# A change to a kernel

A Trainium2 kernel in raw Bass. Each change is traced through the code before it is run; then its result is given, and at the end why.

## The inputs

From the reference program:

~~~python
D_MODEL = 1024
BATCH = 1
SEQ = 128
DEPTH = 1
DEC_BATCH = 1
DEC_SEQ = 512
PAST_LEN = 128
GRID_W = 64
EPS = 1e-6
MLA_HEADS = 8
MLA_NOPE = 64
MLA_ROPE = 32
MLA_V = 64
Q_LORA = 256
KV_LORA = 128
ROPE_BASE = 10000.0
ATTN_BLOCK = 128
RET_HEADS = 4
RET_DK = 128
RET_DV = 128
RET_CHUNK = 64
MIX_A = MLA_HEADS * MLA_V
MIX_B = RET_HEADS * RET_DV
IN_SIZES = (Q_LORA, KV_LORA, MLA_ROPE, RET_HEADS * RET_DK, RET_HEADS * RET_DK, MIX_B, MIX_B, D_MODEL, D_MODEL)
D_IN = Q_LORA + KV_LORA + MLA_ROPE + 2 * RET_HEADS * RET_DK + 2 * MIX_B + 2 * D_MODEL
PEER_HEADS = 8
PEER_DQ = 256
N_KEYS = 128
N_EXPERTS = N_KEYS * N_KEYS
PEER_TOPK = 16
PEER_BLOCK = 128
kernel_name = 'hybrid_mla_retention_peer_diffusion_step'
~~~

The reference program's inputs, by name, type and shape:

~~~text
x_prompt: float32 [1, 128, 1024]
x_sample: float32 [1, 512, 1024]
c: float32 [1, 1024]
cache_ckv: float32 [1, 1, 128, 128]
cache_krope: float32 [1, 1, 128, 32]
state_ret_fwd: float32 [1, 1, 4, 128, 128]
state_ret_bwd: float32 [1, 1, 4, 128, 128]
c_ctx: float32 [1024]
w_mod: float32 [1, 1024, 6144]
b_mod: float32 [1, 6144]
norm_mix: float32 [1, 1024]
norm_ffn: float32 [1, 1024]
norm_final: float32 [1024]
w_in: float32 [1, 1024, 4512]
q_norm: float32 [1, 256]
kv_norm: float32 [1, 128]
w_uq: float32 [1, 256, 768]
w_ukv: float32 [1, 128, 1024]
ret_logit_fwd: float32 [1, 4]
ret_logit_bwd: float32 [1, 4]
ret_gn: float32 [1, 512]
w_up_a: float32 [1, 512, 1024]
w_up_b: float32 [1, 512, 1024]
w_o: float32 [1, 1024, 1024]
peer_wq: float32 [1, 1024, 2048]
peer_keys1: float32 [1, 8, 128, 128]
peer_keys2: float32 [1, 8, 128, 128]
peer_u: float32 [1, 16384, 1024]
peer_v: float32 [1, 16384, 1024]
~~~

## The kernel

This version passes the check below. Parts that the changes do not touch are left out, as marked.

~~~python
from contextlib import ExitStack
import numpy as np
import concourse.bass as bass
from concourse import mybir
F32 = mybir.dt.float32
U32 = mybir.dt.uint32
F16 = mybir.dt.float16
BF16 = mybir.dt.bfloat16
ACT = mybir.ActivationFunctionType
ALU = mybir.AluOpType
AX = mybir.AxisListType
P = 128
# ... lines 13 to 15 left out
N = NCTX + NLAT
NT = N // P
# ... lines 18 to 21 left out
HEADS, NOPE, ROPE, VD = 8, 64, 32, 64
QK = NOPE + ROPE
ATT_SCALE = QK ** -0.5
RH, DK = 4, 128
# ... lines 26 to 32 left out
M_CQ, M_CKV, M_KR, M_RQ, M_RK, M_RV, M_RG, M_GATE, M_END = 0, 2, 3, 4, 8, 12, 16, 20, 36
# ... lines 34 to 38 left out
GATE_UP = 2.0 ** 14
# ... lines 40 to 60 left out
    def __init__(self, eng, sem, n=0):
        self.eng, self.sem, self.n = eng, sem, n
# ... lines 63 to 66 left out
def build(nc, a, outs):
    y_prompt, y_sample, new_ckv, new_kr, new_sf, new_sb = outs
    gates_d = nc.dram_tensor("gates_scratch", (16, P, N), F32, kind="Internal").ap()
    scores_d = nc.dram_tensor("scores_scratch", (NT, P, 16 * NK), F32, kind="Internal").ap()
    x2_d = nc.dram_tensor("x2_scratch", (NT, P, D), F32, kind="Internal").ap()
    act_d = nc.dram_tensor("act_scratch", (NK, P, NLAT), F32, kind="Internal").ap()
    wgt_d = nc.dram_tensor("wgt_scratch", (P, NLAT // WB, NK * WB), F32, kind="Internal").ap()
    with ExitStack() as top:
# ... lines 75 to 89 left out
        Q_UP, Q_U = M_END // 4, M_END // 4 + KC
        def two_power(link, total, tmp, inv, scale):
            link(nc.vector.tensor_scalar(tmp.bitcast(U32), total.bitcast(U32), 1, 0x3F800000,
                                         ALU.logical_shift_right, ALU.bitwise_and))
            link(nc.vector.tensor_scalar(inv, tmp, 2.0 ** 50, 2.0 ** -70, ALU.mult, ALU.max))
            return nc.vector.reciprocal(scale, inv)
# ... lines 96 to 100 left out
        class Linear:
            def __init__(self, ctx, tag, w_dram):
                self.tag, self.w, self.ps, self.total_ps = tag, w_dram, None, None
# ... lines 104 to 115 left out
            def sem(self, what, b):
                return s(f"{self.tag}_{what}{b}")
            @staticmethod
            def scales(q):
                return {Q_UP: (1, 2), Q_UP + 1: (1, 2), Q_UP + 2: (3,), Q_UP + 3: (3,)}.get(q, (0,)) if isinstance(q, int) else (0,)
            def inverses(self, q):
                return sum(len(self.scales(i)) for i in range(q)) if isinstance(q, int) else q + 2
            def load(self, sp, q, b):
                sp.wait_ge(self.sem("split", b), q)
                sp.dma_start(self.raw[b][:, :, :].rearrange("p k m -> p (k m)"),
                             self.w[bass.ds(4 * q + b, 1)].rearrange("o p m -> p (o m)")
                             ).then_inc(self.sem("loaded", b), 16)
            def square(self, act, q, b):
                act.wait_ge(self.sem("loaded", b), 16 * q + 16)
                act.wait_ge(self.sem("total", b // 2), q)
                act.wait_ge(self.sem("square", (b + 3) % 4), q + (b > 0))
                nc.scalar.activation(self.junk[:], self.raw[b][:], ACT.Square, accum_out=self.ssq[:, b:b + 1]
                                     ).then_inc(self.sem("square", b), 1)
            def total(self, pe, q, g):
                pe.wait_ge(self.sem("square", 2 * g), q + 1)
                pe.wait_ge(self.sem("square", 2 * g + 1), q + 1)
                pe.wait_ge(self.sem("scaled", 1 - g), q + g)
                nc.tensor.matmul(self.total_ps[:, 2 * g:2 * g + 2], ones[:], self.ssq[:, 2 * g:2 * g + 2],
                                 start=True, stop=True).then_inc(self.sem("total", g), 1)
            def scale(self, dve, q, g):
                c = slice(2 * g, 2 * g + 2)
                dve.wait_ge(self.sem("total", g), q + 1)
                for b in (2 * g, 2 * g + 1):
                    dve.wait_ge(self.sem("split", b), q)
                    dve.wait_ge(self.sem("inverse", b), self.inverses(q))
                link = Chain(dve, self.sem("chain", g), 2 * q)
                two_power(link, self.total_ps[:, c], self.tmp[:, c], self.inv[:, c], self.wsc[:, c]
                          ).then_inc(self.sem("scaled", g), 1)
            def inverse(self, dve, q, b):
                dve.wait_ge(self.sem("scaled", b // 2), q + 1)
# ... lines 151 to 154 left out
            def inverse_act(self, act, q, b):
                act.wait_ge(self.sem("scaled", b // 2), q + 1)
                nc.scalar.activation(self.out_inv[:, 0, b:b + 1], self.inv[:, b:b + 1], ACT.Copy, scale=hinv[:, 0:1]
                                     ).then_inc(self.sem("inverse", b), 1)
            def head(self, act, q, b):
                act.wait_ge(self.sem("scaled", b // 2), q + 1)
                act.wait_ge(self.sem("product", b), q)
                nc.scalar.activation(self.hi[b][:], self.raw[b][:], ACT.Copy, scale=self.wsc[:, b:b + 1]
                                     ).then_inc(self.sem("head", b), 1)
            def rest(self, dve, q, b):
                dve.wait_ge(self.sem("scaled", b // 2), q + 1)
                dve.wait_ge(self.sem("head", b), q + 1)
                nc.vector.scalar_tensor_tensor(out=self.lo[b][:], in0=self.raw[b][:], scalar=self.wsc[:, b:b + 1],
                                               in1=self.hi[b][:], op0=ALU.mult, op1=ALU.subtract
                                               ).then_inc(self.sem("split", b), 1)
# ... lines 170 to 203 left out
            def act_slab(self, act, q, b, left=2):
                if (to := self.ahead(q, b, 3, left)):
                    self.head(act, *to)
                if (to := self.ahead(q, b, 5, left)):
                    self.square(act, *to)
            def dve_before(self, dve, q, b, left=2, inverse=True):
                if b % 2 and (to := self.ahead(q, b, 3, left)):
                    self.scale(dve, to[0], to[1] // 2)
                if inverse and (to := self.ahead(q, b, 1, left)):
                    self.inverse(dve, *to)
            def dve_after(self, dve, q, b, left=2):
                if (to := self.ahead(q, b, 3, left)):
                    self.rest(dve, *to)
# ... lines 217 to 219 left out
            def pe_before(self, pe, q, b, left=2):
                if b % 2 and (to := self.ahead(q, b, 3, left)):
                    self.total(pe, to[0], to[1] // 2)
# ... lines 223 to 225 left out
        class Second:
            def __init__(self, ctx):
# ... lines 228 to 249 left out
                self.sum, self.tmp, self.inv, self.scale = (sb(ctx, f"vp_{n}", [P, 2, 2]) for n in ("sum", "tmp", "inv", "scale"))
                self.yinv = sb(ctx, "vp_yinv", [P, 2])
                self.total_ps = None
# ... lines 253 to 259 left out
            def load(self, sp, i, gp):
                sp.wait_ge(s(f"vp_v_split{gp}"), VG * i)
                sp.dma_start(self.v_raw[gp][:, :, :].rearrange("p c d -> p (c d)"),
                             a["v"][:, bass.ds((2 * i + gp) * VG * D, VG * D)]).then_inc(s(f"vp_ld_v{gp}"), 16)
                sp.wait_ge(s(f"vp_a_split{gp}"), VG * i)
                sp.dma_start(self.w_raw[gp][:, :, :], wgt_d[:, :, bass.ds((2 * i + gp) * VG * WB, VG * WB)]
                             ).then_inc(s(f"vp_ld_w{gp}"), 16)
                sp.dma_start(self.g_act[gp][:, :, :], act_d[bass.ds((2 * i + gp) * VG, VG)].rearrange("c p n -> p c n")
                             ).then_inc(s(f"vp_ld_a{gp}"), 16)
# ... lines 269 to 283 left out
            def heads_v(self, act, i, gp):
                act.wait_ge(s(f"vp_scaled{gp}"), i + 1)
                for c_ in range(VG):
                    nc.scalar.activation(self.v_hi[gp][:, c_, :], self.v_raw[gp][:, c_, :], ACT.Copy,
                                         scale=self.scale[:, gp, 0:1]).then_inc(s(f"vp_v_head{gp}"), 1)
            def heads_a(self, act, i, gp):
                act.wait_ge(s(f"vp_scaled{gp}"), i + 1)
                for c_ in range(VG):
                    nc.scalar.activation(self.a_hi[gp][:, c_, :], self.g_act[gp][:, c_, :], ACT.Copy,
                                         scale=self.scale[:, gp, 1:2]).then_inc(s(f"vp_a_head{gp}"), 1)
# ... lines 294 to 303 left out
            def total(self, pe, i, gp):
                pe.wait_ge(s(f"vp_sq{gp}"), 2 * i + 2)
                pe.wait_ge(s(f"vp_scaled{gp}"), i)
                nc.tensor.matmul(self.total_ps[:, gp, :], ones[:], self.sum[:, gp, :], start=True, stop=True
                                 ).then_inc(s(f"vp_total{gp}"), 1)
            def scales(self, dve, i, gp):
                link = Chain(dve, s(f"vp_chain{gp}"), 2 * i)
                dve.wait_ge(s(f"vp_total{gp}"), i + 1)
                two_power(link, self.total_ps[:, gp, :], self.tmp[:, gp, :], self.inv[:, gp, :], self.scale[:, gp, :]
# ... lines 313 to 316 left out
            def split_v(self, dve, i, gp, c_):
                dve.wait_ge(s(f"vp_v_head{gp}"), VG * i + c_ + 1)
                nc.vector.scalar_tensor_tensor(out=self.v_lo[gp][:, c_, :], in0=self.v_raw[gp][:, c_, :],
                                               scalar=self.scale[:, gp, 0:1], in1=self.v_hi[gp][:, c_, :],
                                               op0=ALU.mult, op1=ALU.subtract).then_inc(s(f"vp_v_split{gp}"), 1)
            def split_a(self, dve, i, gp, c_):
                dve.wait_ge(s(f"vp_a_head{gp}"), VG * i + c_ + 1)
                nc.vector.scalar_tensor_tensor(out=self.a_lo[gp][:, c_, :], in0=self.g_act[gp][:, c_, :],
                                               scalar=self.scale[:, gp, 1:2], in1=self.a_hi[gp][:, c_, :],
# ... lines 326 to 342 left out
        lin = Linear(hidden, "lin", a["w_all"])
        C_MIX, C_FFN, C_QN, C_KVN, C_GN, C_LOG = 0, 8, 16, 18, 19, 23
        with ExitStack() as mixer:
# ... lines 346 to 362 left out
            def norm_dve(dve, link, tag, ps, wrk, c_norm, m_shift, m_scale, k, total):
# ... lines 364 to 378 left out
                act_scale(dve, link, k, total, tag + "_scaled")
                split_dve(dve, tag, k)
            def total_pe(pe, tag, total, k, n):
                pe.wait_ge(s(tag + "_hsq"), n)
                nc.tensor.matmul(total, ones[:], hsum[:, k, 0:n], start=True, stop=True).then_inc(s(tag + "_total"), 1)
            def split_act(act, tag, k):
                act.wait_ge(s(tag + "_scaled"), 1)
                for kc in range(KC):
                    nc.scalar.activation(h_hi[:, kc, :], act_buf[:, kc, :], ACT.Copy, scale=hscale[:, k:k + 1]
# ... lines 388 to 404 left out
            with ExitStack() as keep:
# ... lines 406 to 416 left out
                with ExitStack() as c1:
# ... lines 418 to 442 left out
                    lin.ps, lin.total_ps = banks, ps_tot[:, :]
                    nq, gq = M_END // 4, M_GATE // 4
                    total = ps_n[:, 0, 400:400 + KC]
# ... lines 446 to 459 left out
                    def _(sp):
# ... lines 461 to 463 left out
                        for i in range(NMW):
# ... lines 465 to 469 left out
                            if i == 7:
                                for b in range(4):
                                    lin.load(sp, 0, b)
                        for b in range(3):
                            lin.load(sp, 1, b)
# ... lines 475 to 479 left out
                        def step(q):
                            for b in range(4):
                                lin.load(sp, q, b)
                        lin.load(sp, 1, 3)
# ... lines 484 to 488 left out
                    def _(act):
# ... lines 490 to 497 left out
                        for b in (0, 1):
                            lin.square(act, 0, b)
                        for b in (0, 1):
                            lin.head(act, 0, b)
                        for b in (2, 3):
                            lin.square(act, 0, b)
                        lin.head(act, 0, 2)
                        norm_act(act, "n1", 0)
                        lin.square(act, 1, 0)
# ... lines 507 to 540 left out
                        def slab(q, b, left):
                            lin.act_slab(act, q, b, left)
                            if q >= gq:
# ... lines 544 to 547 left out
                                nc.scalar.activation(halves(gate[b]), lin.out(b), ACT.Sigmoid,
                                                     scale=lin.out_inv[:, 0, b:b + 1]
# ... lines 550 to 555 left out
                    def _(dve):
                        link = Chain(dve, s("dve1"))
                        nc.vector.memset(csil, 0.0).then_inc(s("csil0"), 1)
                        for i in range(NMW):
# ... lines 560 to 567 left out
                            if i in (10, 13):
                                lin.scale(dve, 0, (i - 10) // 3)
                            if i in (11, 12, 14):
                                lin.rest(dve, 0, min(i - 11, 2))
# ... lines 572 to 576 left out
                        norm_dve(dve, link, "n1", None, None, C_MIX, 0, KC, 0, total)
# ... lines 578 to 680 left out
                    def _(pe):
# ... lines 682 to 690 left out
                        for i in range(NMW):
# ... lines 692 to 704 left out
                            if i in (10, 11):
                                lin.total(pe, 0, i - 10)
                        gather(NMW - 1)
                        total_pe(pe, "n1", total, 0, KC)
# ... lines 709 to 779 left out
                with ExitStack() as c2:
                    W = NLAT + 384
                    CTX, UNITS = 2, 2 + HEADS
# ... lines 783 to 787 left out
                    st_out = flat_p[:, 2 * N:2 * N + 2 * RH * DK].rearrange("p (g h d) -> p g h d", g=2, h=RH)
                    dmat = [b[:, :, :].rearrange("p k m -> p (k m)")[:, 0:W] for b in lin.raw]
                    steps = [lin.junk[:, :, :].rearrange("p k m -> p (k m)").bitcast(F32), sb(c2, "steps1", [P, NLAT])]
                    ksteps = sb(c2, "ksteps", [P, 2 * RH])
                    state = sb(c2, "state", [P, 2, RH, DK])
                    inv_e = ckv[:, 512:512 + P]
                    rv_tok = sb(c2, "rv_tok", [P, NT, 512])
# ... lines 795 to 806 left out
                    halfmax = flat_p[:, W:W + 8 * UNITS].rearrange("p (u k) -> p u k", k=8)
                    rowmax = flat_p[:, W + 8 * UNITS:W + 12 * UNITS].rearrange("p (u k) -> p u k", k=4)
# ... lines 809 to 811 left out
                    pr = pb(c2, "pr", [P, 512])
                    rs = pb(c2, "rs", [P, 512])
                    ry = pb(c2, "ry", [P, 512])
                    PIECES = RH * NT
                    def max_at(u, part=0):
                        return u if u < CTX else CTX + 8 * (u - CTX) + part
                    def key_at(u, k=0):
                        return u if u < CTX else CTX + 5 * (u - CTX) + k
                    def done(u):
                        return key_at(u + 1)
                    def ctx_heads(u):
                        return [u + 2 * i for i in range(4)]
                    def slots(body):
                        for u in range(CTX, UNITS):
                            for k in range(5):
                                body(u, k, 5 * (u - CTX - 1) + k)
                    def out_of(h_x, p):
# ... lines 829 to 834 stand in the diff
                        for dst, name in ((steps[0], "steps0"), (steps[1][:], "steps1"), (ksteps[:], "ksteps"), (state[:], "state"),
                                          (inv_e, "inv_k"), (rel[0], "rel0"), (msk[0], "msk0"),
                                          (rel[1], "rel1"), (msk[1], "msk1")):
                            sp.dma_start(dst, a[name]).then_inc(s("ret_ld"), 16)
# ... lines 839 to 844 stand in the diff
                        def negate(u):
                            act.wait_ge(s("rows"), u + 1)
                            if u < CTX:
                                dst = q_h[QK:QK + 1, u:HEADS:2, 0:NCTX]
                                src = pr[QK:QK + 1, :].rearrange("p (i n) -> p i n", i=4)
                            else:
                                dst, src = q_h[QK:QK + 1, u - CTX, NCTX:N], pr[QK:QK + 1, :]
                            nc.scalar.activation(dst, src, ACT.Copy, scale=-1.0).then_inc(s("qrow"), 1)
                        def exponent(u, k=0):
                            i = key_at(u, k)
                            act.wait_ge(s("s_mm"), i + 1)
                            if i >= 4:
                                act.wait_ge(s("a_mm"), i - 3)
                            nc.scalar.activation(p_t[i % 4][:], pa[i % 2][:], ACT.Exp, scale=ATT_SCALE
                                                 ).then_inc(s("exp"), 1)
                        def take(u):
                            p, g = u // 2, u % 2
                            act.wait_ge(s("a_mm"), done(u))
# ... lines 863 to 870 left out
                        def decays(h):
                            for g in (0, 1):
                                if h:
                                    act.wait_ge(s("dmat"), h)
                                nc.scalar.activation(dec[g], rel[g], ACT.Exp, scale=lg[:, RH * g + h:RH * g + h + 1]
                                                     ).then_inc(s("dec"), 1)
                        def query_decays(h):
                            for g in (0, 1):
                                if h:
                                    act.wait_ge(s("ret_st"), h)
                                nc.scalar.activation(qdec[g][:], steps[g][:, :], ACT.Exp,
                                                     scale=lg[:, RH * g + h:RH * g + h + 1]).then_inc(s("qexp"), 1)
                        for h in range(RH):
                            nc.scalar.activation(proj[:, M_RG + h, :], proj[:, M_RG + h, :], ACT.Silu).then_inc(s("silu_g"), 1)
                        act.wait_ge(s("lg_abs"), 1)
                        nc.scalar.activation(lgw[:, 1, :], lgw[:, 0, :], ACT.Exp, scale=-1.0).then_inc(s("lg_exp"), 1)
# ... lines 887 to 897 left out
                        def body(u, k, i):
# ... lines 899 to 904 left out
                            if k == 2 and u + 1 < UNITS:
                                negate(u + 1)
                            if u == CTX and k < 3:
                                decays(k + 1)
                            if i % NT == NT - 2 and i < PIECES - 2:
                                query_decays((i + 2) // NT)
                            h = u - CTX - 3
                            if k == 4 and 0 <= h < RH:
                                act.wait_ge(s("centred"), h + 1)
                                nc.scalar.activation(t, y_t[:, h, :], ACT.Square).then_inc(s("gn_sq"), 1)
                            h = u - CTX - 4
                            if k == 1 and 0 <= h < RH:
                                act.wait_ge(s(f"gn{h}_var"), 1)
                                nc.scalar.activation(root, var, ACT.Abs_reciprocal_sqrt).then_inc(s(f"gn{h}_root"), 1)
                            if k == 3 and 0 <= h < RH:
                                act.wait_ge(s("ret_out"), h + 1)
                                nc.scalar.activation(h_lo[:, RH + h, :].bitcast(BF16), y_t[:, h, :], ACT.Square,
# ... lines 922 to 929 stand in the diff
                                                 ).then_inc(s("ret_hi"), 1)
                        high(UNITS // 2 - 1)
                    @block.vector
                    def _(dve):
                        link = Chain(dve, s("dve2"))
                        V = nc.vector
                        x = cols[:, C_LOG:C_LOG + 8]
                        def maximum(u, part=0):
                            i = max_at(u, part)
                            dve.wait_ge(s("m_mm"), i + 1)
                            if u < CTX:
                                V.tensor_reduce(rowmax[:, u, :], pm[i % 2][:, :].rearrange("p (i n) -> p i n", i=4),
                                                AX.X, ALU.max).then_inc(s("m_read"), 1)
                            else:
# ... lines 944 to 961 left out
                        def turned(k):
                            dve.wait_ge(s("turned3"), k + 1)
                            dst = rv_tok[:, k, :] if k < NT else rk_tok
# ... lines 965 to 975 left out
                        def mask(i):
                            h, j = i // NT, i % NT
# ... lines 978 to 980 left out
                            if i >= 2:
                                dve.wait_ge(s("ret_av"), i - 1)
                            n, c0 = (NCTX, 384) if j == 0 else (NLAT, 384 - P * (j - 1))
                            V.scalar_tensor_tensor(out=scm[i % 2][:, 0:n], in0=rs[:, 0:n], scalar=RET_SCALE,
                                                   in1=dmat[h][:, c0:c0 + n], op0=ALU.mult, op1=ALU.mult
                                                   ).then_inc(s("ret_masked"), 1)
# ... lines 987 to 999 left out
                        act_scale(dve, link, 1, pr[:, 400:400 + NALL // P], "att_scaled")
# ... lines 1001 to 1019 left out
                        dve.wait_ge(s("turned3_read"), NT + 1)
                        dve.wait_ge(s("kst_exp"), 1)
                        for g in (0, 1):
                            for h in range(RH):
                                cs = slice(h * DK, h * DK + DK)
                                V.tensor_scalar(kdec[g][:, cs], rk_tok[:, cs], ksteps[:, RH * g + h:RH * g + h + 1],
                                                RET_SCALE, ALU.mult, ALU.mult).then_inc(s("kdec"), 1)
                        for g in (0, 1):
                            for h in range(RH):
                                k = g * RH + h
# ... lines 1030 to 1032 left out
                        def body(u, k, i):
                            h = u - CTX - 4
                            if k == 1 and 0 <= h < RH:
# ... lines 1036 to 1040 left out
                            if u + 2 < UNITS and k < 4:
# ... lines 1042 to 1045 left out
                            if 0 <= i < PIECES:
                                mask(i)
                            if i % NT == 1 and 0 < i < PIECES:
                                dve.wait_ge(s("ret_av"), i)
                                V.tensor_copy(y_t[:, i // NT, 0:NCTX], ry[:, 0:NCTX]).then_inc(s("y_ctx"), 1)
                            if i % NT == 0 and 0 < i <= PIECES:
                                dve.wait_ge(s("ret_av"), i)
                                V.tensor_copy(y_t[:, i // NT - 1, NCTX:N], ry[:, :]).then_inc(s("y_lat"), 1)
                            if u == CTX and k < 3:
                                decay_matrix(k + 1)
                            if i % NT == NT - 1 and i < PIECES - 1:
                                query_decays((i + 1) // NT)
# ... lines 1058 to 1066 left out
                            if k == 2 and 0 <= h < RH:
                                dve.wait_ge(s(f"gn{h}_root"), 1)
                                link(V.tensor_tensor(t, root, root, ALU.mult))
                                link(V.tensor_tensor(t, t, var, ALU.mult))
                                link(V.tensor_scalar(t, t, -0.5, 1.5, ALU.mult, ALU.add))
                                link(V.tensor_tensor(r, root, t, ALU.mult))
                                link(V.scalar_tensor_tensor(out=y_t[:, h, :], in0=y_t[:, h, :],
                                                            scalar=cols[:, C_GN + h:C_GN + h + 1],
                                                            in1=r, op0=ALU.mult, op1=ALU.mult))
                                dve.wait_ge(s("silu_g"), h + 1)
                                V.tensor_tensor(y_t[:, h, :], y_t[:, h, :], proj[:, M_RG + h, :], ALU.mult
                                                ).then_inc(s("ret_out"), 1)
                            h = u - CTX - 3
                            if k == 4 and 0 <= h < RH:
                                dve.wait_ge(s("gn_mean"), h + 1)
                                dve.wait_ge(s("y_lat"), h + 1)
                                dve.wait_ge(s("y_ctx"), h + 1)
                                for half in (0, 1):
# ... lines 1085 to 1090 stand in the diff
                        invert(last, 1)
                        normalise(last)
                        dve.wait_ge(s("ret_total"), 1)
                        act_scale(dve, link, 2, pr[:, 400:400 + RH], "ret_scaled")
                        for h in range(RH):
                            dve.wait_ge(s("ret_hi"), h + 1)
                            V.scalar_tensor_tensor(out=h_lo[:, RH + h, :], in0=y_t[:, h, :], scalar=hscale[:, 2:3],
# ... lines 1098 to 1103 stand in the diff
                            i = max_at(u, part)
                            if i >= 2:
                                pe.wait_ge(s("m_read"), i - 1)
                            if u < CTX:
                                for j, h in enumerate(ctx_heads(u)):
                                    last = nc.tensor.matmul(pm[i % 2][:, j * P:j * P + P], q_h[0:QK, h, 0:NCTX],
                                                            k_h[0:QK, h, 0:NCTX], start=True, stop=True)
                            else:
                                h, q0, k0 = u - CTX, NCTX + (part // 2) * P, NCTX + (part % 2) * NH2
                                last = nc.tensor.matmul(pm[i % 2][:, 0:NH2], q_h[0:QK, h, q0:q0 + P], k_h[0:QK, h, k0:k0 + NH2],
                                                        start=True, stop=True)
                            last.then_inc(s("m_mm"), 1)
                        def rows(u):
                            if u < CTX:
                                pe.wait_ge(s("m_read"), u + 1)
                            else:
                                pe.wait_ge(s("maxed"), u - CTX + 1)
                            if u:
                                pe.wait_ge(s("qrow"), u)
                            if u == CTX:
                                pe.wait_ge(s("att_scaled"), 1)
                            for j in range(4):
                                last = nc.tensor.matmul(pr[QK:QK + 1, j * P:j * P + P], rowmax[:, u, j:j + 1], ident[:],
                                                        start=True, stop=True, tile_position=(0, QK))
                            last.then_inc(s("rows"), 1)
                        def score(u, k=0):
                            i = key_at(u, k)
                            if i >= 2:
                                pe.wait_ge(s("exp"), i - 1)
                            if k == 0:
                                pe.wait_ge(s("qrow"), u + 1)
# ... lines 1135 to 1143 left out
                        def attend(u, k=0):
                            i = key_at(u, k)
# ... lines 1146 to 1155 left out
                            last.then_inc(s("a_mm"), 1)
                        def turn(k):
                            if k >= 2:
                                pe.wait_ge(s("turned3_read"), k - 1)
                            for h in range(RH):
                                src = proj[:, M_RV + h, k * P:k * P + P] if k < NT else proj[:, M_RK + h, 0:P]
                                last = nc.tensor.transpose((rs, ry)[k % 2][:, h * P:h * P + P], src, ident[:])
                            last.then_inc(s("turned3"), 1)
                        def ret_score(i):
                            h, j = i // NT, i % NT
                            if i:
                                pe.wait_ge(s("ret_masked"), i)
# ... lines 1168 to 1170 left out
                        def ret_values(i):
                            h, j = i // NT, i % NT
                            pe.wait_ge(s("ret_masked"), i + 1)
                            v = rv_tok[:, j, h * DK:h * DK + DK]
                            if j == 0:
                                if h:
                                    pe.wait_ge(s("y_lat"), h)
                                nc.tensor.matmul(ry[:, 0:NCTX], v, scm[i % 2][:, 0:NCTX], start=True, stop=True
                                                 ).then_inc(s("ret_av"), 1)
                                return
                            if j == 1:
# ... lines 1182 to 1185 left out
                                ins.then_inc(s("ret_st"), 1)
                            last = nc.tensor.matmul(ry[:, :], v, scm[i % 2][:, :], start=False, stop=(j == NT - 1))
                            last.then_inc(s("ret_av"), 1)
# ... lines 1189 to 1207 left out
                        pe.wait_ge(s("qrow"), 2)
                        nc.tensor.matmul(pr[:, 400:400 + NALL // P], ones[:], hsum[:, 1, 0:NALL // P], start=True, stop=True
# ... lines 1210 to 1217 left out
                        pe.wait_ge(s("turned3_read"), NT + 1)
                        pe.wait_ge(s("kdec"), 2 * RH)
                        for k in range(2 * RH):
                            g, h = k // RH, k % RH
# ... lines 1222 to 1227 left out
                        def body(u, k, i):
# ... lines 1229 to 1235 left out
                            if k == 0 and 0 <= h < RH:
                                pe.wait_ge(s("centred"), h + 1)
                            if k == 1 and 0 <= h < RH:
                                pe.wait_ge(s("gn_sq"), h + 1)
                                pe.wait_ge(s("m_read"), max_at(u + 2, 2) if u + 2 < UNITS else max_at(UNITS))
                                mean_of(t, "gn_var")
                                pe.wait_ge(s(f"gn{h}_var"), 1)
                            if u + 2 < UNITS and k < 4:
                                maximum(u + 2, 2 * k)
                                maximum(u + 2, 2 * k + 1)
                            if k == 2 and u + 1 < UNITS:
                                rows(u + 1)
                            if 0 <= i < PIECES:
                                if i == 0:
                                    pe.wait_ge(s("st_read"), 2 * RH)
                                ret_score(i)
                            if 0 < i <= PIECES:
                                ret_values(i - 1)
                            h = u - CTX - 3
                            if k == 4 and 0 <= h < RH:
                                pe.wait_ge(s("y_lat"), h + 1)
# ... lines 1257 to 1264 stand in the diff
                banks = [pb(c4, f"mrg_ps{b}", [P, 2, 512]) for b in (0, 1)]
                spare = pb(c4, "mrg_spare", [P, 4, 512])
                lin.ps, lin.total_ps = banks, spare[:, 0, 0:4]
                q_t = sb(c4, "q_t", [P, 16, N])
                gates = [[q_t[:, KC * g + m, :] for m in range(KC)] for g in (0, 1)]
                wrk = [sb(c4, f"n2_{n}", [P, N]) for n in ("var", "root", "r", "t")]
                gm = sb(c4, "gm", [P, 4, 2])
                x2_tok = [sb(c4, f"x2_tok{b}", [P, D]) for b in (0, 1)]
                keys_t = sb(c4, "keys_t", [P, 16, NK])
                sc_tok = [sb(c4, f"sc_tok{b}", [P, 16 * NK]) for b in (0, 1)]
                total = banks[1][:, 0, 0:KC]
                UP, WO, WQ, LAST = 0, KC, 2 * KC, 4 * KC
                block = c4.enter_context(nc.Block())
                def slabs_in(slab):
                    for sl in range(LAST):
# ... lines 1280 to 1287 stand in the diff
                        lin.load(sp, Q_UP + 1 + m // 4, m % 4)
                        if m == 3:
                            sp.dma_start(x_t[:], a["x_t"]).then_inc(s("ld_x4"), 16)
                        if m == 5:
                            sp.dma_start(keys_t[:], a["keys_t"]).then_inc(s("ld_keys"), 16)
                    for sl in range(4 + KC, LAST + 4):
                        lin.load(sp, Q_UP + sl // 4, sl % 4)
                    for tt in range(NT):
                        sp.wait_ge(s("sc_read"), 4 * tt + 4)
                        sp.dma_start(scores_d[tt], sc_tok[tt % 2][:]).then_inc(s(f"sc_st{tt % 2}"), 16)
                    sp.wait_ge(s("sc_st0"), 48)
                    sp.wait_ge(s("sc_st1"), 32)
                    sp.wait_ge(s("x2_st0"), 48)
# ... lines 1301 to 1313 stand in the diff
                            act.wait_ge(s(f"x2_st{(k // 2) % 2}"), 16 * (k // 4))
                        act.wait_ge(s("x2_turned"), k + 1)
                        nc.scalar.activation(x2_tok[(k // 2) % 2][:, 512 * (k % 2):512 * (k % 2) + 512],
                                             spare[:, 1 + k % 3, :], ACT.Copy).then_inc(s("x2_read"), 1)
                        if k % 2:
                            act.wait_ge(s("x2_read"), k + 1)
                            act.dma_start(x2_d[k // 2], x2_tok[(k // 2) % 2][:]).then_inc(s(f"x2_st{(k // 2) % 2}"), 16)
                    def h_square(tag, k, kc, junk):
                        nc.scalar.activation(junk, act_buf[:, kc, :], ACT.Square,
                                             accum_out=hsum[:, k, kc:kc + 1]).then_inc(s(tag + "_hsq"), 1)
                    def slab(sl, q, b, left):
                        if UP < sl <= WO:
                            m = sl - 1
                            act.wait_ge(lin.sem("evac", m % 4), Q_UP + 1 + m // 4)
                            h_square("m", 3, m, wrk[m // 2].bitcast(BF16)[:, m % 2 * N:m % 2 * N + N])
                            if m == KC - 1:
                                split_act(act, "m", 3)
                        if WO < sl <= WQ:
                            m = sl - 1
                            act.wait_ge(lin.sem("evac", m % 4), Q_UP + 1 + m // 4)
                            act.wait_ge(s("m_split"), KC)
                            nc.scalar.activation(act_buf[:, m - WO, :], x_t[:, m - WO, :], ACT.Square).then_inc(s("n2_sq"), 1)
                        if sl == WQ:
                            root_act(act, "n2", wrk)
                            for k in range(3):
                                x2_copy(k)
                            for kc in range(KC):
                                act.wait_ge(s("n2_h"), 2 * kc + 2)
                                h_square("n2", 0, kc, h_lo[:, kc, :].bitcast(BF16))
                                if kc + 3 < 2 * NT:
                                    x2_copy(kc + 3)
                            split_act(act, "n2", 0)
                        lin.act_slab(act, q, b, left)
                    slabs_in(slab)
# ... lines 1348 to 1358 stand in the diff
                        if sl == WO:
                            dve.wait_ge(s("m_total"), 1)
                            act_scale(dve, link, 3, total, "m_scaled")
                            split_dve(dve, "m", 3)
                            lin.inverse(dve, q, b)
                        if sl == WQ:
                            norm_dve(dve, link, "n2", spare[:, 2:4, :], wrk, C_FFN, 3 * KC, 4 * KC, 0, total)
                            lin.inverse(dve, q, b)
                        if WO + 2 < sl < WQ:
                            k = sl - WO - 2
                            dve.wait_ge(s("n2_sq"), k + 1)
                            if k > 1:
                                dve.wait_ge(s("n2_sum"), k - 1)
                            nc.vector.tensor_tensor(act_buf[:, 0, :], act_buf[:, 0, :], act_buf[:, k, :], ALU.add
# ... lines 1373 to 1375 left out
                        if sl < WO:
                            for g, what in enumerate(("first", "product")):
                                dve.wait_ge(lin.sem(what, b), q + 1 - (Q_UP if g == 0 else 0))
# ... lines 1379 to 1397 left out
                            nc.vector.tensor_scalar(gm[:, b, g:g + 1], mod[:, m + 2 * KC:m + 2 * KC + 1, g],
                                                    lin.out_inv[:, 0, b:b + 1], None, ALU.mult).then_inc(s(f"gm{b}"), 1)
                        dve.wait_ge(s(f"gm{b}"), 2 * ((sl - WO) // 4) + 2)
                        ps = lin.ps[b % 2]
                        for g, bank, c0, c1_, x0 in ((0, 0, 0, NCTX, 0), (1, 0, NCTX, NH2, NCTX), (1, 1, 0, NH2, NH2)):
                            ins = nc.vector.scalar_tensor_tensor(
                                out=x_t[:, m, x0:x0 + c1_ - c0], in0=ps[:, bank, c0:c1_], scalar=gm[:, b, g:g + 1],
                                in1=x_t[:, m, x0:x0 + c1_ - c0], op0=ALU.mult, op1=ALU.add)
                        ins.then_inc(lin.sem("evac", b), 1)
                    slabs_in(slab)
                    for k in range(4 * NT):
                        if k >= 8:
                            dve.wait_ge(s(f"sc_st{(k // 4) % 2}"), 16 * (k // 8))
                        dve.wait_ge(s("sc_mm"), k + 1)
                        nc.vector.tensor_copy(sc_tok[(k // 4) % 2][:, 512 * (k % 4):512 * (k % 4) + 512],
# ... lines 1413 to 1420 stand in the diff
                        for k in (0, KC - 2, KC - 1):
                            for half in (0, 1):
                                last = nc.tensor.matmul(spare[:, 2 + half, 0:NH2], ones[:], act_buf[:, k, half * NH2:half * NH2 + NH2],
                                                        start=(k == 0), stop=(k == KC - 1))
                        last.then_inc(s("n2_meansq"), 1)
                    def turn(k):
                        if k >= 3:
                            pe.wait_ge(s("x2_read"), k - 2)
                        if k == 1:
                            pe.wait_ge(s("n2_var"), 1)
                        for j in range(4):
                            last = nc.tensor.transpose(spare[:, 1 + k % 3, j * P:j * P + P],
                                                       x_t[:, 4 * (k % 2) + j, (k // 2) * P:(k // 2) * P + P], ident[:])
                        last.then_inc(s("x2_turned"), 1)
                    def slab(sl, q, b, left):
                        staged = None
                        if sl == WO:
                            total_pe(pe, "m", total, 3, KC)
                            staged = "m_split"
                        if sl == WQ:
                            mean_square()
                            for k in range(2 * NT):
                                turn(k)
                            total_pe(pe, "n2", total, 0, KC)
# ... lines 1445 to 1454 left out
                    for k in range(4 * NT):
# ... lines 1456 to 1475 left out
        with ExitStack() as c5:
# ... lines 1477 to 1518 left out
            second.total_ps = ps_h[:, 0, 0:4].rearrange("p (g n) -> p g n", g=2)
            lin.ps, lin.total_ps = banks, ps_tot[:, :]
# ... lines 1521 to 1538 left out
            def _(sp):
# ... lines 1540 to 1542 left out
                def quad(q):
                    for b in range(4):
                        lin.load(sp, q, b)
# ... lines 1546 to 1553 left out
                def tile(t, more):
                    for m in range(SEG):
                        lin.load(sp, *at(t, m))
# ... lines 1557 to 1565 left out
                second.load(sp, 0, 0)
                sp.wait_ge(s("routed"), ROUTE_OPS * NT)
                sp.wait_ge(s("picked"), 2 * NT)
# ... lines 1569 to 1572 left out
                second.load(sp, 0, 1)
            @block.scalar
            def _(act):
                def column(q, b, left=2):
# ... lines 1577 to 1581 left out
                    nc.scalar.activation(ga[b][:], lin.ps[b % 2][:, 0, :], ACT.Gelu_apprx_tanh,
                                         scale=lin.out_inv[:, 0, b:b + 1]).then_inc(lin.sem("evac", b), 1)
# ... lines 1584 to 1589 left out
                lin.square(act, Q_U + 1, 0)
# ... lines 1591 to 1599 left out
                def evict(t, k):
# ... lines 1601 to 1603 left out
                    for half in (0, 1):
                        n0 = (k % (NBATCH // 2)) * OB + half * QB
                        act.wait_ge(s(f"gates_mm{half}"), NBATCH * t + k + 1)
                        nc.scalar.activation(stage[blk][:, :, n0:n0 + QB],
                                             ps_w[half][:, :, :].rearrange("p n k -> p k n"), ACT.Copy,
                                             scale=1.0 / GATE_UP).then_inc(s(f"gates_read{half}"), 1)
# ... lines 1610 to 1640 left out
                nc.scalar.activation(coef0, dots[:], ACT.Gelu_apprx_tanh, scale=hinv[:, 0:1]).then_inc(s("dots_act"), 1)
# ... lines 1642 to 1834 left out
            def _(pe):
# ... lines 1836 to 1871 left out
                def last_slab(q, b, left):
                    lin.pe_slab(pe, q, b, left)
                    if (left, b) == (0, 1):
                        second.total(pe, 0, 0)
                rolled(pe, Q_U + NK // 4, last_slab, Q_U + (NK - TAIL) // 4)
        s.clear("vp_")
        with ExitStack() as c:
            second.split_home()
            acc = sb(c, "acc", [P, NT, D])
# ... lines 1881 to 1885 left out
            st = sb(c, "st", [P, 5, NT])
# ... lines 1887 to 1889 left out
            second.total_ps = pb(c, "ps_tot", [P, 2, 2])
# ... lines 1891 to 1900 left out
            def _(sp):
                for b in range(4):
                    sp.wait_ge(s(f"vp_act_st{b}"), 16 * (NK // 4))
                def step(i):
                    for gp in (0, 1):
                        second.load(sp, i, gp)
                step(1)
                sp.dma_start(nf[:], a["norm_final"]).then_inc(s("ld7"), 16)
                for k in range(NT):
                    sp.dma_start(x2[k][:, :], x2_d[k]).then_inc(s("ld7"), 16)
                run(sp, 2, npass, step)
                for k in range(NT):
# ... lines 1913 to 1915 left out
                sp.wait_ge(s("st_y"), 16 * NT)
            @block.scalar
            def _(act):
# ... lines 1919 to 1933 left out
                for k in range(2 * KC):
                    nc.scalar.activation(diag[:, k, :], ident[:], ACT.Copy,
                                         scale=mod[:, 5 * KC + k % KC, k // KC:k // KC + 1]).then_inc(s("diag"), 1)
# ... lines 1937 to 1941 left out
                for k in range(NT):
# ... lines 1943 to 1948 left out
                root(act, NT - 1)
            @block.vector
            def _(dve):
# ... lines 1952 to 2016 left out
                def residual(k):
                    if k == 0:
                        dve.wait_ge(s("row_add"), PICKS)
                        dve.wait_ge(s("g2"), 4)
                        dve.wait_ge(s("ld7"), 16 * (NT + 1))
# ... lines 2022 to 2046 left out
                for k in range(1, NT):
# ... lines 2048 to 2053 left out
                finish(NT - 2)
                variance(NT - 1)
                finish(NT - 1)
            @block.tensor
            def _(pe):
                def products(i, gp, j=None, ngp=None):
# ... lines 2060 to 2062 left out
                    for r in range(R):
# ... lines 2064 to 2074 left out
                        if r == 2 and ngp is not None:
                            second.total(pe, j, ngp)
# ... lines 2077 to 2085 left out
                def step(i, more=True, first=False):
                    if first:
                        second.total(pe, i, 1)
# ... lines 2089 to 2144 left out
def constants():
# ... lines 2146 to 2153 left out
    return {
# ... lines 2155 to 2160 left out
        "ksteps": np.concatenate([np.repeat(P - 1 - p, RH, 1), np.repeat(p, RH, 1)], 1),
# ... lines 2162 to 2164 left out
OUTS = [("y_prompt", (NCTX, D)), ("y_sample", (NLAT, D)), ("new_ckv", (NCTX, 128)), ("new_kr", (NCTX, ROPE)),
        ("new_sf", (DK, RH, DK)), ("new_sb", (DK, RH, DK))]
# ... lines 2167 to 2178 left out
~~~

## The check

Each version is built for the chip and then run in the instruction-level simulator with its race detector on. The run must end, and the outputs must be finite and agree with the reference within bounds. A version can fail by a data race, a semaphore race, a deadlock, NaN or inf, wrong values, a read of memory that it has not written, or a refusal by the build. The simulator fills memory that was never written with NaN and refuses most reads of bytes that still belong to an earlier tile.

## Change 1, to the kernel above

~~~diff
--- before.py
+++ after.py
@@ -829,6 +829,7 @@
                         return h_x[:, 0:4, 0:NCTX] if p == 0 else h_x[:, p - 1, NCTX:N]
                     def pair_of(buf, p):
                         return buf[:, :].rearrange("p (i n) -> p i n", i=4) if p == 0 else buf[:, :]
+                    lin.total_ps = pr[:, 408:412]
                     block = c2.enter_context(nc.Block())
                     @block.sync
                     def _(sp):
@@ -839,6 +840,9 @@
                         sp.wait_ge(s("st_read"), 2 * RH)
                         for g, dst in ((0, new_sf), (1, new_sb)):
                             sp.dma_start(dst, st_out[:, g, :, :]).then_inc(s("st_state"), 16)
+                        for b in range(4):
+                            sp.wait_ge(s("ret_masked"), NT * b + NT)
+                            lin.load(sp, Q_UP, b)
                         sp.wait_ge(s("st_state"), 32)
                     @block.scalar
                     def _(act):
@@ -922,8 +926,14 @@
                                                      accum_out=hsum[:, 2, h:h + 1]).then_inc(s("ret_hsq"), 1)
                             if k == 4 and u % 2 == 0:
                                 high(u // 2 - 1)
+                            if u == UNITS - 2 and k < 4:
+                                lin.square(act, Q_UP, k)
                         slots(body)
                         take(UNITS - 1)
+                        act.wait_ge(s("ret_av"), PIECES)
+                        act.wait_ge(s("ret_st"), RH)
+                        for b in range(3):
+                            lin.head(act, Q_UP, b)
                         act.wait_ge(s("ret_scaled"), 1)
                         for h in range(RH):
                             nc.scalar.activation(h_hi[:, RH + h, :], y_t[:, h, :], ACT.Copy, scale=hscale[:, 2:3]
@@ -1085,6 +1095,8 @@
                                     cs = slice(half * NH2, half * NH2 + NH2)
                                     ins = V.tensor_tensor(y_t[:, h, cs], y_t[:, h, cs], pm[half][:, 0:NH2], ALU.subtract)
                                 ins.then_inc(s("centred"), 1)
+                            if u == UNITS - 1 and k in (2, 4):
+                                lin.scale(dve, Q_UP, k // 2 - 1)
                         slots(body)
                         last = UNITS // 2 - 1
                         invert(last, 0)
@@ -1098,6 +1110,9 @@
                                                    in1=h_hi[:, RH + h, :], op0=ALU.mult, op1=ALU.subtract
                                                    ).then_inc(s("ret_lo"), 1)
                         low(last)
+                        dve.wait_ge(s("a_mm"), key_at(UNITS))
+                        for b in range(3):
+                            lin.rest(dve, Q_UP, b)
                     @block.tensor
                     def _(pe):
                         def maximum(u, part=0):
@@ -1257,8 +1272,13 @@
                                 pe.wait_ge(s("y_ctx"), h + 1)
                                 pe.wait_ge(s("m_read"), max_at(min(u + 2, UNITS - 1), 7) + 1)
                                 mean_of(y_t[:, h, :], "gn_mean")
+                            if u == UNITS - 1 and k in (1, 3):
+                                if k == 1:
+                                    pe.wait_ge(s("qrow"), UNITS)
+                                lin.total(pe, Q_UP, k // 2)
                         slots(body)
                         pe.wait_ge(s("qrow"), UNITS)
+                        pe.wait_ge(lin.sem("scaled", 1), Q_UP + 1)
                         total_pe(pe, "ret", pr[:, 400:400 + RH], 2, RH)
             s.clear("lin")
             with ExitStack() as c4:
@@ -1280,8 +1300,6 @@
                         slab(sl, Q_UP + sl // 4, sl % 4, 1 if sl >= LAST - 4 else 2)
                 @block.sync
                 def _(sp):
-                    for b in range(4):
-                        lin.load(sp, Q_UP, b)
                     for m in range(KC):
                         for g in (0, 1):
                             sp.dma_start(gates[g][m], gates_d[m + KC * g]).then_inc(s(f"gate_ld{m}{g}"), 16)
@@ -1301,13 +1319,6 @@
                     sp.wait_ge(s("x2_st1"), 32)
                 @block.scalar
                 def _(act):
-                    for b in (0, 1):
-                        lin.square(act, Q_UP, b)
-                    for b in (0, 1):
-                        lin.head(act, Q_UP, b)
-                    for b in (2, 3):
-                        lin.square(act, Q_UP, b)
-                    lin.head(act, Q_UP, 2)
                     lin.square(act, Q_UP + 1, 0)
                     def x2_copy(k):
                         if k >= 4:
@@ -1348,11 +1359,6 @@
                 @block.vector
                 def _(dve):
                     link = Chain(dve, s("dve4"))
-                    lin.scale(dve, Q_UP, 0)
-                    for b in (0, 1):
-                        lin.rest(dve, Q_UP, b)
-                    lin.scale(dve, Q_UP, 1)
-                    lin.rest(dve, Q_UP, 2)
                     lin.inverse(dve, Q_UP, 0)
                     def slab(sl, q, b, left):
                         m = sl % KC
@@ -1413,8 +1419,6 @@
                                               spare[:, k % 4, :]).then_inc(s("sc_read"), 1)
                 @block.tensor
                 def _(pe):
-                    lin.total(pe, Q_UP, 0)
-                    lin.total(pe, Q_UP, 1)
                     def mean_square():
                         pe.wait_ge(s("n2_sq"), KC)
                         pe.wait_ge(s("n2_sum"), KC - 3)
~~~

### Trace

1. The hunks, in order.
   - (a) `lin.total_ps = pr[:, 408:412]` puts the weight totals into PSUM bank `pr` during c2.
   - (b) SP loads quad `Q_UP` into `lin.raw[0..3]` after `ret_masked`.
   - (c) ACT runs `lin.square(act, Q_UP, k)` at u = UNITS-2, writing `junk` and `ssq`. After the slots it runs three `head`s into `lin.hi[0..2]`.
   - (d) DVE runs `lin.scale` at u = UNITS-1, k = 2 and 4.
   - (e) DVE runs three `rest`s into `lin.lo[0..2]` after `a_mm`.
   - (f) PE runs `lin.total` at u = UNITS-1, k = 1 and 3, and waits on `scaled1` before the ret total.
   - (g) c4 loses those loads, squares, heads, scales, rests and totals.

2. Numbers. N = 640, so NT = 5, PIECES = 20, UNITS = 10, CTX = 2 and Q_UP = 36//4 = 9. Slots run u = 2..9, k = 0..4, with i = 5(u-3)+k. Thus i = 0 falls at u = 3, k = 0, and i = 19 at u = 6, k = 4.

3. Does `s.clear("lin")`, now between the moved work and c4, wipe the counts? The kept c4 `lin.square(act, Q_UP + 1, 0)` waits for loaded0 at 16·10+16 = 176, which one load from zero cannot give. The old c4 load waited for split at 9 straight after the same clear, and the last block waits on `vp_act_st` after `s.clear("vp_")`. The argument therefore names the prefix that is kept. Counts at 10 survive, and this closes.

4. Hunk (b): may the DMA overwrite live data? `dmat = [b[...][:, 0:W] for b in lin.raw]`, with W = 512+384 = 896 of 1024 columns, and `mask(i)` reads `dmat[h]` with h = i//5. Load b waits for `ret_masked` >= 5b+5.
   - b = 0: 5, which is masks 0..4 of head 0.
   - b = 1: 10.
   - b = 3: 20, which is mask 19.

   The increment sits on the reading instruction itself, so those reads are complete. `decay_matrix(1..3)` runs at u = 2, and each matrix is read by its own head's masks. `lin.load` also waits for split at 9, the count c1 left and the old c4 load needed. Each load adds 16 to its own loaded semaphore, 144 to 160, one in flight per semaphore.

5. Could SP block a producer? Its earlier wait is `st_read` >= 8, and PE's `if i == 0` waits for the same count at the start of the pieces. The masks finish at u = 6. ACT first needs the load at u = 8, and no mask waits on ACT at u = 8. No cycle here.

6. Hunk (c): `steps[0]` is `lin.junk` bitcast. Does the first square overwrite steps still needed? `query_decays` on ACT runs for i%5 == 3 and i < 18, so at i = 3, 8 and 13; the last is u = 5, k = 3, for head 3. Its `qexp` is consumed by DVE ahead of head 3's latent pieces, whose results return to ACT through `ret_out` and `centred`; ACT waits on `centred` at 3 at u = 7, k = 4. Head 3's own chain reaches ACT at u = 8, k = 4. For the square at u = 8, k = 0, the loaded0 wait alone covers only head 0. The SP program reaches load 3 after mask 19, and that mask follows head 3's start. Nothing else printed reads `steps[0]`.

7. Squares' counts. Square 0 needs total0 >= 9 and square3 >= 9, both left by c1. Square 1 needs square0 >= 10, square 2 needs square1 >= 10, and square 3 needs square2 >= 10, each given by the preceding one at k = 0, 1, 2. This closes.

8. Hunks (a) and (f): who else uses `pr`? `rows(u)` writes `pr[96, 0:512]`, and `negate(u)` reads it and increments `qrow`. The columns 408:412 lie inside that row. `rows(9)` is issued at u = 8, k = 2 and `negate(9)` at the same slot. PE at u = 9, k = 1 waits for `qrow` >= 10, so the last read is complete; at u = 9 no `rows(10)` exists. The attention total at 400:406 was consumed before `rows(CTX)`, which waits for `att_scaled`.

9. Bank conflict inside the new pair. Total 0 needs square0 and square1 >= 10 and scaled1 >= 9. DVE reads 408:410 at k = 2 after total0 >= 10. Total 1 at k = 3 needs scaled0 >= 10, whose increment is on the last instruction of the scale chain. DVE reads 410:412 at k = 4. The ret total then waits for scaled1 >= 10, so it cannot meet that read. The Trainium skill's PSUM page asks for ordering by bank and quadrant, and every PE/DVE pair here has it. Each matmul is start and stop, so cleared bits harm no open group.

10. Deadlock around u = 9. For the new `total` 0 and its `qrow` wait, PE at k = 1 needs ACT work of u = 8 only. DVE at k = 2 first does the group norm root, needing ACT at (9,1), then waits for total0 from PE at (9,1), already issued after the `gn3_var` handshake. PE at k = 3 needs that scale; the ACT root needs no PE work after k = 3. DVE at k = 4 needs total 1. Inverse counts are 9 = `inverses(9)`, since quads 0..8 have one scale each, and split is 9. The chain starts at 18, as in c4. No cycle on the printed lines.

11. The tail. ACT passes `take(9)`, which waits for `a_mm` >= `key_at(10)` = 2+40 = 42, then `ret_av` >= 20, `ret_st` >= 4, scaled >= 10 and product >= 9. What `hi` and `lo` hold in c2 is in lines left out. The waits match PE readers of `p_t` (42 attends), `scm` (20 values) and `qdec` (4 state products). DVE's rests wait for `a_mm` >= 42 and head >= 10, so they inherit ACT's waits too. DVE reaches `ret_hi` before its rests, while ACT's heads need only scaled1 from DVE at (9,4); the order is acyclic.

12. Hunk (g): c4 starts with head and split at 10 for b = 0..2 and scaled, total and square at 10. Slab b = 3 of the quad is taken by `act_slab` and `dve_after`, three ahead, as before. The load of Q_UP+1 needs split0 >= 10, which c2 now gives. `lin.total_ps` is reset to `spare[:, 0, 0:4]` before c4's block, so later totals use live PSUM. `raw`, `hi`, `lo` and `wsc` belong to `Linear(hidden, ...)`, which outlives c2.

13. Weighing. No certain fault appears. The riskiest new access is the total into `pr` over the row that `negate` reads, closed by `pe.wait_ge(s("qrow"), UNITS)`. Next come the heads and rests into buffers reused in c2, guarded by `ret_av`, `ret_st` and `a_mm`; an unseen alias there is the remaining doubt. The forecast is that the version passes.

Verdict before the run: it passes the check (chance of passing: 76 in 100).

### Result

The version passed the check.

## Why change 1 passed

A near version failed with a data race:

~~~text
PsumBankConflict: PSUM bank conflict (core 0): DVE READ(pr) and the earlier PE WRITE(pr) both use PSUM bank 5, partitions 0-31, and nothing orders them: the earlier instruction is PE instruction #2301 and engine DVE is only synchronized with PE instructions through #2300.
Prior Instruction I-5060 :  PE Matmult wait:S[ret_hsq]>=4 out=[dt.float32@pr_set+400:[[512, 128], [1, 4]]] in=[dt.float32@hsum_set+16:[[32, 128], [1, 4]], dt.float32@ones_set:[[128, 128], [1, 128]]] start_tensor_calc=True stop_tensor_calc=True tile_size=(128, 128) tile_position=(0, 0)  update:S[ret_total]++1
[cut]
~~~

From that version to this one:

~~~diff
--- before.py
+++ after.py
@@ -1096,9 +1096,9 @@
                                     ins = V.tensor_tensor(y_t[:, h, cs], y_t[:, h, cs], pm[half][:, 0:NH2], ALU.subtract)
                                 ins.then_inc(s("centred"), 1)
+                            if u == UNITS - 1 and k in (2, 4):
+                                lin.scale(dve, Q_UP, k // 2 - 1)
                         slots(body)
                         last = UNITS // 2 - 1
                         invert(last, 0)
-                        lin.scale(dve, Q_UP, 0)
-                        lin.scale(dve, Q_UP, 1)
                         invert(last, 1)
                         normalise(last)
@@ -1273,8 +1273,11 @@
                                 pe.wait_ge(s("m_read"), max_at(min(u + 2, UNITS - 1), 7) + 1)
                                 mean_of(y_t[:, h, :], "gn_mean")
+                            if u == UNITS - 1 and k in (1, 3):
+                                if k == 1:
+                                    pe.wait_ge(s("qrow"), UNITS)
+                                lin.total(pe, Q_UP, k // 2)
                         slots(body)
                         pe.wait_ge(s("qrow"), UNITS)
-                        lin.total(pe, Q_UP, 0)
-                        lin.total(pe, Q_UP, 1)
+                        pe.wait_ge(lin.sem("scaled", 1), Q_UP + 1)
                         total_pe(pe, "ret", pr[:, 400:400 + RH], 2, RH)
             s.clear("lin")
~~~

The most exposed spot is PSUM tile `pr`, which besides the rows and the attention total now holds two results: the weight totals in columns 408:412 and the ret total in 400:404. Disjoint columns do not separate them. The rule, stated in the Trainium skill's PSUM page and applied by the message, is that a PE write and a DVE read of one bank and quadrant must be ordered.

The pair is ordered by `pe.wait_ge(lin.sem("scaled", 1), Q_UP + 1)`, placed before `total_pe(pe, "ret", ...)`. "scaled" is incremented on the last instruction of `two_power`, after its first instruction has read `total_ps`, so at 10 the read is over. The pair of totals is ordered the same way by `total`'s own wait for scaled0 at 10.

The near version had both `lin.total` calls directly before the ret total, with no "scaled" wait between. Its message names the ret matmul (`wait:S[ret_hsq]>=4`, `pr_set+400`) as PE #2301 and DVE as synchronized only through #2300. #2300 is likely `total` 1, and the read likely that of `lin.scale(dve, Q_UP, 1)`.

The passing version also moves totals and scales into slots of u = 9, with `qrow` at UNITS protecting `negate`'s read of the row. Whether the added wait alone would suffice was not run.

On a chip. No chip run of this version is shown, and a pass in the simulator leaves that open.

The trace in hindsight. The forecast was right. Step 9 decided it: "The ret total then waits for scaled1 >= 10" is exactly the order the near version lacked. Step 13 ranked the `qrow` wait as riskiest; the failure shown concerns the other guard.

Step 6 is false in "at i = 3, 8 and 13": u = 2, k = 3 gives i = -2, and -2 % 5 = 3, so four calls run, heads 0 to 3. Its last call, at i = 13, is right. Its closing is thin; the firmer order is `centred` at 3, issued on DVE after the `y_lat` copy that waits for `ret_av` at 20.

Step 8's "400:406" rests on NALL, which is not printed. Steps 3 and 11 rested on unprinted clear and buffer lines; the pass settles those for the simulator only.

To carry over. When a PSUM tile takes on a second small result in other columns, check that each PE write into that bank waits for the other engine's last read of it, not only for its own inputs.
